# A change to a kernel

A Trainium2 kernel in raw Bass. Each change is traced through the code before it is run; then its result is given, and at the end why.

## The inputs

From the reference program:

~~~python
D_MODEL = 1024
BATCH = 1
SEQ = 256
DEPTH = 2
POOL_GROUPS = 4
POOL_GROUP_DIM = 64
POOL_WINDOWS = (2, 4, 8, 16)
POOL_DIM = POOL_GROUPS * POOL_GROUP_DIM
ATT_HEADS = 8
HEAD_DIM = 64
ATT_DIM = ATT_HEADS * HEAD_DIM
MOBA_BLOCK = 256
MOBA_TOPK = 3
MOBA_Q_CHUNK = 64
ROPE_THETA = 10000.0
SGU_GROUPS = 4
SGU_GROUP_DIM = 64
SGU_DIM = SGU_GROUPS * SGU_GROUP_DIM
SGU_CHUNK = 128
CONV_DIM = 256
CONV_WIDTH = 31
N_BRANCH = 4
FF_DIM = -(-8 * D_MODEL // (3 * 256)) * 256
IN_DIM = POOL_DIM + 3 * ATT_DIM + 2 * SGU_DIM + 2 * CONV_DIM
EPS = 1e-6
NEG = -1e30
kernel_name = 'hybrid_pool_moba_sgu_conv_gated_block'
_drawn_inputs = setup_inputs
def setup_inputs(seed: int = 0) -> dict:
    key = jax.random.key(seed)
    ks = jax.random.split(key, 32)
    L, D = DEPTH, D_MODEL
    def nrm(k, shape, scale):
        return jax.random.normal(k, shape, jnp.float32) * scale
    x = nrm(ks[0], (BATCH, SEQ, D), 1.0)
    positions = (jax.random.randint(ks[1], (BATCH, 1), 0, 1024) + jnp.arange(SEQ)[None, :]).astype(jnp.int32)
    return {
        'x': x,
        'positions': positions,
        'norm_mix_g': 1.0 + nrm(ks[2], (L, D), 0.05),
        'w_in': nrm(ks[3], (L, D, IN_DIM), D ** -0.5),
        'w_gate': nrm(ks[4], (L, D, N_BRANCH * D), D ** -0.5),
        'b_gate': nrm(ks[5], (L, N_BRANCH * D), 0.1),
        'pool_w': nrm(ks[6], (L, POOL_GROUPS, POOL_GROUP_DIM, POOL_GROUP_DIM), POOL_GROUP_DIM ** -0.5),
        'pool_scale': 1.0 + nrm(ks[7], (L, POOL_DIM), 0.1),
        'sgu_norm_g': 1.0 + nrm(ks[8], (L, SGU_DIM), 0.05),
        'sgu_norm_b': nrm(ks[9], (L, SGU_DIM), 0.02),
        'sgu_w': nrm(ks[10], (L, SGU_GROUPS, SGU_CHUNK, SGU_CHUNK), SGU_CHUNK ** -0.5),
        'sgu_b': 1.0 + nrm(ks[11], (L, SGU_GROUPS, SGU_CHUNK), 0.1),
        'conv_w': nrm(ks[12], (L, CONV_WIDTH, CONV_DIM), CONV_WIDTH ** -0.5),
        'conv_b': nrm(ks[13], (L, CONV_DIM), 0.02),
        'conv_norm_g': 1.0 + nrm(ks[14], (L, CONV_DIM), 0.05),
        'conv_norm_b': nrm(ks[15], (L, CONV_DIM), 0.02),
        'w_proj_a': nrm(ks[16], (L, POOL_DIM, D), POOL_DIM ** -0.5),
        'w_proj_b': nrm(ks[17], (L, ATT_DIM, D), ATT_DIM ** -0.5),
        'w_proj_c': nrm(ks[18], (L, SGU_DIM, D), SGU_DIM ** -0.5),
        'w_proj_d': nrm(ks[19], (L, CONV_DIM, D), CONV_DIM ** -0.5),
        'w_o': nrm(ks[20], (L, D, D), D ** -0.5),
        'norm_ffn_g': 1.0 + nrm(ks[21], (L, D), 0.05),
        'w_ffn_in': nrm(ks[22], (L, D, 2 * FF_DIM), D ** -0.5),
        'w_ffn_out': nrm(ks[23], (L, FF_DIM, D), FF_DIM ** -0.5),
        'final_norm_g': 1.0 + nrm(ks[24], (D,), 0.05),
    }
def setup_inputs(seed=0):
    import zlib
    import numpy as np
    out = dict(_drawn_inputs(seed))
    spreads = {}
    factors = {'sgu_norm_g': 3.877,
     'sgu_norm_b': 8.0,
     'conv_b': 3.351,
     'conv_norm_b': 6.914,
     'conv_norm_g': 3.013}
    for name, (base, spread) in spreads.items():
        noise = np.random.default_rng([zlib.crc32(name.encode()), seed]).standard_normal(out[name].shape)
        drawn = base * np.exp(spread * noise) if base else spread * noise
        out[name] = __import__('jax').numpy.asarray(drawn.astype(out[name].dtype))
    for name, factor in factors.items():
        out[name] = (out[name] * factor).astype(out[name].dtype)
    return out
~~~

## The kernel

This version passes the check below. Parts that the changes do not touch are left out, as marked.

~~~python
from contextlib import ExitStack
import numpy as np
import concourse.bass as bass
from concourse import mybir
ALU = mybir.AluOpType
ACT = mybir.ActivationFunctionType
AX = mybir.AxisListType
F32 = mybir.dt.float32
F32R = mybir.dt.float32r
BF16 = mybir.dt.bfloat16
I32 = mybir.dt.int32
P = 128
# ... lines 13 to 15 left out
HEAD_DIM = 64
ROPE_THETA = 10000.0
PAD = 16
RING = 3
UC = 256
W_IN_UNITS = (("q", 256), ("q", 512), ("k", 768), ("k", 1024), ("sgu_v", 2048), ("glu_gate", 2560),
# ... lines 22 to 65 left out
def build(nc, T, out, inv_freq, inv_count):
    L, D, IN_DIM = T["w_in"].shape
    S = T["x"].shape[1]
    FF = T["w_ffn_out"].shape[1]
    KT = D // P
# ... lines 71 to 75 left out
    with ExitStack() as ctx:
        def sb(name, shape, dt=F32):
            return ctx.enter_context(nc.sbuf_tensor(name, shape, dt))
        def sem(name):
            return ctx.enter_context(nc.semaphore(name))
        raw = [sb(f"raw{s}", [P, 8 * UC]) for s in range(RING)]
        w_hi = [sb(f"w_hi{s}", [P, 8 * UC], F32R) for s in range(RING)]
        w_lo = [sb(f"w_lo{s}", [P, 8 * UC], F32R) for s in range(RING)]
        x_res = sb("x_res", [P, KT, S])
        sq = sb("sq", [P, KT, S])
        act2 = sb("act2", [P, KT, 2, S], F32R)
        act_hi, act_lo = act2[:, :, 0, :], act2[:, :, 1, :]
# ... lines 88 to 121 left out
        gain_rows = sb("gain_rows", [2 * L * KT, P])
        gains = sb("gains", [P, 2 * L * KT])
# ... lines 124 to 131 left out
        ident = sb("ident", [P, P])
        ones = sb("ones", [P, P])
        zeros = sb("zeros", [P, P], BF16)
# ... lines 135 to 138 left out
        ifreq = sb("ifreq", [P, 1])
# ... lines 140 to 150 left out
        banks = ctx.enter_context(nc.psum_tensor("bank", [P, 8, 512], F32))
        bank = [banks[:, b, :] for b in range(8)]
        raw_full = [sem(f"raw_full{s}") for s in range(RING)]
        raw_claimed = sem("raw_claimed")
        swap_claimed = sem("swap_claimed")
        hi_ready = [sem(f"hi_ready{s}") for s in range(RING)]
        lo_ready = [sem(f"lo_ready{s}") for s in range(RING)]
# ... lines 158 to 163 stand in the diff
        diag_ready = sem("diag_ready")
        rms_done = sem("rms_done")
        angles_ready = sem("angles_ready")
# ... lines 167 to 173 left out
        ydp_done = sem("ydp_done")
# ... lines 175 to 181 left out
        act_hi_ready = sem("act_hi_ready")
        act_lo_ready = sem("act_lo_ready")
# ... lines 184 to 217 left out
        gain_in = sem("gain_in")
        gains_ready = sem("gains_ready")
        pos_in = sem("pos_in")
# ... lines 221 to 233 stand in the diff
            return t[:, :].rearrange("p (k n) -> p k n", n=D)
        def low(b):
            return bank[b][:, :].rearrange("p (f s) -> p f s", f=2)
# ... lines 237 to 243 left out
        pos_i = gates[:, 8, :].bitcast(I32)
# ... lines 245 to 247 left out
        def _(sp):
            def load(l, slot, use, src, n=UC):
                sp.wait_ge(lo_ready[slot], l * USES + use + 1)
                sp.sem_inc(raw_claimed, 1)
                sp.dma_start(raw[slot][:, :].rearrange("p (k n) -> p k n", n=n), src)\
                    .then_inc(raw_full[slot], 16)
            def swap(l, i):
                sp.wait_ge(bank_free[i], free_at(l, i, f"unit{i}", True))
                sp.sem_inc(swap_claimed, 1)
                src = qk[:, 2 * i:2 * i + 2, :]
                for half in range(2):
                    for head in range(2):
                        a, b = 64 * head + 32 * half, 64 * head + 32 * (1 - half)
                        sp.dma_start(swapped[a:a + 32, 2 * i:2 * i + 2, :], src[b:b + 32, :, :])\
                            .then_inc(swap_in[i], 16)
            def cols(w, l, c0):
                return w[l].rearrange("(k p) n -> p k n", p=P)[:, :, c0:c0 + UC]
            def down(l, r0):
                return T["w_ffn_out"][l].rearrange("(j k p) n -> j p k n", p=P, k=2)[r0]
            def ffn_load(l, kind, j, slot, use):
                if kind == "G":
                    load(l, slot, use, T["w_ffn_in"][l].rearrange("(k p) (h j n) -> h j p k n", p=P, h=2, n=UC)[0, j])
                elif kind == "U":
# ... lines 271 to 279 stand in the diff
                        src = T["w_in"][l].rearrange("(h k p) n -> h p k n", p=P, h=2)
                        load(l, slot, use, src[u - 7, :, :, 1280:1792], n=512)
                    elif u < U_GATE:
                        load(l, slot, use, cols(T["w_in"], l, W_IN_UNITS[u][1]))
                    elif gate_of(u):
                        branch, dp = gate_of(u)
                        load(l, slot, use, cols(T["w_gate"], l, branch * D + dp * UC))
                    elif u in (U_PROJ_A, U_PROJ_C, U_PROJ_D):
                        w = T["w_proj_" + {U_PROJ_A: "a", U_PROJ_C: "c", U_PROJ_D: "d"}[u]]
                        load(l, slot, use, w[l].rearrange("(k p) n -> p k n", p=P), n=D)
                    elif u < U_WO:
                        load(l, slot, use, T["w_proj_b"][l].rearrange("(j k p) n -> j p k n", p=P, k=2)[u - U_PROJ_B],
                             n=D)
                    else:
                        load(l, slot, use, cols(T["w_o"], l, (u - U_WO) * UC))
                ffn_load(l, "G", 0, U_FFN % RING, U_FFN // RING)
                ffn_load(l, "U", 0, (U_FFN + 1) % RING, (U_FFN + 1) // RING)
                with sp.Fori(0, FF_ITERS) as it:
                    for c in range(6):
                        ffn_load(l, "GUO"[c % 3], it * 2 + c // 3 + (c % 3 != 2),
                                 (U_LOOP + c) % RING, it * 2 + (U_LOOP + c) // RING)
                for u in range(U_TAIL, UNITS):
                    c = u - U_TAIL
# ... lines 303 to 309 stand in the diff
                    cs = slice(512 * half, 512 * half + 512)
                    sp.wait_ge(ready, count)
                    sp.dma_start(out[0].rearrange("(t p) d -> t p d", p=P)[t, :, cs], o_nat[:, t, cs])\
                        .then_inc(out_done, 16)
            sp.wait_ge(out_done, 16 * 2 * TT)
        @block.gpsimd
        def _(pool):
            nc.gpsimd.memset(ident[:, :], 0.0).then_inc(pre_const, 1)
            pool.wait_ge(pre_const, 1)
            nc.gpsimd.affine_select(out=ident[:, :], in_=ident[:, :], compare_op=ALU.not_equal, fill=1.0,
                                    base=0, pattern=[[-1, P]], channel_multiplier=1).then_inc(pre_const, 1)
            nc.gpsimd.memset(ones[:, :], 1.0).then_inc(pre_const, 1)
            nc.gpsimd.memset(causal[:, :], 0.0)
            nc.gpsimd.memset(zeros[:, :], 0.0)
            nc.gpsimd.memset(conv_h[:, :, :], 0.0)
            nc.gpsimd.memset(pool_w[:, :, :], 0.0)
            nc.gpsimd.memset(xa[:, :, 0:PAD], 0.0).then_inc(pre_const, 1)
            pool.wait_ge(pre_const, 4)
            nc.gpsimd.tensor_copy(ident16[:, :], ident[:, :])
            nc.gpsimd.affine_select(out=causal[:, :], in_=causal[:, :], compare_op=ALU.is_ge, fill=NEG,
                                    base=0, pattern=[[-1, P]], channel_multiplier=1).then_inc(pre_const, 1)
# ... lines 331 to 338 left out
            magic = 1.5 * 2.0 ** 23
            c1 = 6.28125
# ... lines 341 to 346 stand in the diff
            chain(G.tensor_scalar(turns[:, 1, :], ang[:, 0, :], 1.0 / (2 * np.pi), 0.25, ALU.mult, ALU.add))
            chain(G.tensor_scalar(turns, turns, magic, None, ALU.add))
            chain(G.tensor_scalar(turns, turns, magic, None, ALU.subtract))
            before = ang.to_broadcast([P, 2, S])
            for c in (c1, c2, c3):
                chain(G.tensor_scalar(prod, turns, -c, None, ALU.mult))
# ... lines 353 to 378 left out
            for l in range(L):
# ... lines 380 to 387 left out
                pool.dma_start(ws_nat[:, :, :], T["sgu_w"][l].rearrange("g t s -> t g s")).then_inc(mats_in, 16)
                pool.dma_start(ln_g[:, :], T["sgu_norm_g"][l].partition_broadcast(P)).then_inc(mats_in, 16)
                pool.dma_start(ln_b[:, :], T["sgu_norm_b"][l].partition_broadcast(P)).then_inc(mats_in, 16)
                for g in range(4):
# ... lines 392 to 394 left out
                    pool.dma_start(pool_w[half, g // 2, half], T["pool_w"][l, g]).then_inc(mats_in, 16)
# ... lines 396 to 407 left out
                for g, total in enumerate((s2[:, 0], s4[:, 0], s8, s16)):
                    half = slice(64 * (g % 2), 64 * (g % 2) + 64)
                    link(l, nc.gpsimd.tensor_tensor(pooled[half, g // 2, :], total[half, PAD:E],
                                                    icnt[half, g // 2, :], ALU.mult))
                nc.gpsimd.tensor_tensor(pooled[:, :, :], pooled[:, :, :], xa[:, :, PAD:E], ALU.subtract)\
# ... lines 413 to 416 left out
                nc.gpsimd.tensor_tensor(conv_a[:, 1, :], conv_a[:, 1, :], par[:, cb:cb + 1].to_broadcast([P, S]),
# ... lines 418 to 422 left out
                    m = gates[:, 2 * dp:2 * dp + 2, :].rearrange("p f s -> p (f s)")
                    nc.gpsimd.tensor_tensor(m, m, mtmp[:, i % 2, :], ALU.add).then_inc(madd_done, 1)
# ... lines 425 to 444 stand in the diff
            def split(l, slot, use):
                act.wait_ge(raw_full[slot], (l * USES + use + 1) * 16)
# ... lines 447 to 460 stand in the diff
                b, what = (6, "R1") if n == 0 else (7, "R2")
                act.wait_ge(rms_done, l * 2 + (n + 1))
                copy(rms_b[:, 0, :], bank[b][:, 0:S]).then_inc(bank_free[b], 1)
            def unit_done(l, u):
                act.wait_ge(w_used[u % RING], l * USES + (u // RING + 2))
            def evac(l, u):
                b = u % 4
                if u < 4:
                    unit_done(l, u)
                    copy(qk[:, 2 * u:2 * u + 2, :], low(b)).then_inc(bank_free[b], 1)
                elif u == 4:
                    unit_done(l, u)
                    act.wait_ge(diag_ready, l * 2 + 1)
                    for t in range(TT):
                        last = nc.scalar.activation(zv[:, t, :], low(b)[:, t, :], ACT.Gelu_apprx_tanh,
                                                    scale=rms_t[:, t:t + 1])
# ... lines 477 to 482 left out
                elif u == 5:
                    act.wait_ge(bank_free[b], free_at(l, b, "unit5", True))
                    nc.scalar.activation(glu_t[:, :, :], glu_t[:, :, :], ACT.Tanh, scale=0.5).then_inc(glu_ready, 1)
# ... lines 486 to 488 left out
                elif gate_of(u):
                    branch, dp = gate_of(u)
                    act.wait_ge(bank_free[b], free_at(l, b, f"unit{u}", True))
                    for f in range(2):
                        k = branch * KT + 2 * dp + f
                        last = nc.scalar.activation(gates[:, k, :], gates[:, k, :], ACT.Tanh, scale=0.5,
                                                    bias=half_bg[:, k:k + 1])
                    last.then_inc(gate_ready, 1)
                    if branch == 3:
                        for i in (2, 3) if dp == 3 else (dp - 1,) if dp else ():
                            act.wait_ge(merged_ready, l * 4 + i + 1)
                            copy(y_hi[:, 2 * i:2 * i + 2, :], gates[:, 2 * i:2 * i + 2, :]).then_inc(act_hi_ready, 1)
# ... lines 501 to 507 stand in the diff
                if u == 4:
                    act.wait_ge(par_done, l + 1)
                    copy(par[:, :], bank[6][:, 0:N_ROWS])
                    r0, k = ROWS["b_gate"]
                    nc.scalar.activation(half_bg[:, :], bank[6][:, r0:r0 + k], ACT.Copy, scale=0.5)\
# ... lines 513 to 516 left out
                if u == 7:
                    act.wait_ge(wst_done, l + 1)
                    copy(wsT[:, :, :], bank[6][:, :].rearrange("p (g s) -> p g s", g=4)).then_inc(bank_free[6], 1)
# ... lines 520 to 528 left out
                if u - 1 in ATT:
                    hp = ATT.index(u - 1)
                    act.wait_ge(rden_ready, l * HP + hp + 1)
                    for i in range(2):
                        for q, (a, b) in enumerate(((0, P), (P, 3 * P))):
                            c = 2 * q + i
                            last = nc.scalar.activation(probs[:, i, a:b], probs[:, i, a:b], ACT.Copy,
                                                        scale=rden[:, c:c + 1])
                    last.then_inc(probs_ready, 1)
                if u - 2 in ATT:
                    hp = ATT.index(u - 2)
                    for i in range(2):
                        act.wait_ge(pt_done, l * 2 * HP + 2 * hp + i + 1)
                        copy(probsT[:, i, :], bank[6 + i][:, 0:3 * P]).then_inc(bank_free[6 + i], 1)
                if u - 3 in ATT:
                    hp = ATT.index(u - 3)
                    act.wait_ge(pv_done, l * HP + hp + 1)
                    copy(y_hi[:, 2 + hp, :], bank[6][:, 0:S]).then_inc(yhi_ready, 1)
                if u == 14:
                    act.wait_ge(yc_ready, l + 1)
                    copy(y_hi[:, 6:8, :], yc_f).then_inc(yhi_ready, 1)
                if u == 16:
                    act.wait_ge(pool_done, l + 1)
                    for f in range(2):
                        c = ROWS["pool_scale"][0] + f
                        last = nc.scalar.activation(ya_f[:, f, :], bank[7][:, f * S:(f + 1) * S], ACT.Copy,
                                                    scale=par[:, c:c + 1])
# ... lines 556 to 562 stand in the diff
                        last = nc.scalar.activation(yd_f[:, f, :], bank[5][:, f * S:(f + 1) * S], ACT.Identity,
                                                    scale=par[:, cg:cg + 1], bias=par[:, cb:cb + 1])
# ... lines 565 to 571 stand in the diff
                    square(l, 1, u - U_WO)
            def ffn_corr(l, slot, use, j, up, first=False):
                if not first:
# ... lines 575 to 577 left out
                copy(o[:, 0, :], c[:, 0, :])
                act.wait_ge(w_used[slot], l * USES + (use + 2))
                copy(o[:, 1, :], c[:, 1, :]).then_inc(corr_copied, 1)
            def ffn_silu(l, j):
                act.wait_ge(ffg_ready, l * FF_STEPS + (j + 1))
                nc.scalar.activation(ff_g, ff_g, ACT.Silu).then_inc(silu_done, 1)
# ... lines 584 to 600 stand in the diff
                        split(l, (u + 3) % RING, (u + 3) // RING)
                    evac(l, u)
                    misc(l, u)
                    if urgent:
                        split(l, (u + 3) % RING, (u + 3) // RING)
                ffn_corr(l, U_FFN % RING, U_FFN // RING, 0, False, True)
                split(l, (U_FFN + 3) % RING, (U_FFN + 3) // RING)
# ... lines 608 to 611 left out
                def ffn_unit(l, base_u, use0, it, c):
                    ahead = c + 2
                    split(l, (base_u + ahead) % RING, use0 + ((base_u + ahead) // RING - base_u // RING))
# ... lines 615 to 626 left out
            for n, h in enumerate((0, 2, 1, 3)):
                act.wait_ge(pre_pe, 2 + n)
# ... lines 629 to 631 left out
            for h in (0, 2):
                o = o_nat[:, h // 2, 0:512]
                nc.scalar.activation(o, o, ACT.Copy, scale=st[:, 2 + h // 2:3 + h // 2]).then_inc(pre_act, 1)
        @block.tensor
        def _(pe):
# ... lines 637 to 640 left out
            def weights(l, slot, use):
                pe.wait_ge(lo_ready[slot], l * USES + use + 2)
            def bank_wait(l, b, what):
                pe.wait_ge(bank_free[b], free_at(l, b, what))
            def unit(l, slot, b, a_hi=act_hi, a_lo=act_lo):
# ... lines 646 to 651 left out
                last.then_inc(w_used[slot], 1)
            def unit_pair(slot, b, i, a_hi=act_hi, a_lo=act_lo):
                hi, lo = kview(w_hi[slot]), kview(w_lo[slot])
                for f in range(2):
                    fs = slice(f * P, f * P + P)
                    for k in (2 * i, 2 * i + 1):
                        last = mm3(low(b)[:, f, :], hi[:, k, fs], lo[:, k, fs], a_hi[:, k, :], a_lo[:, k, :],
                                   k == 0 and f == 0, k == KT - 1, skip=True)
                return last
            def unit_early(slot, b, ready):
                for i in range(KT // 2):
                    pe.wait_ge(act_lo_ready, ready + (i + 1))
                    last = unit_pair(slot, b, i)
                last.then_inc(w_used[slot], 1)
            def unit_natural(slot, b):
# ... lines 667 to 674 left out
                last.then_inc(w_used[slot], 1)
            def unit_v(slot, half):
# ... lines 677 to 684 left out
                last.then_inc(w_used[slot], 1)
# ... lines 686 to 693 left out
            def unit_rows(slot, b0, hi_in, lo_in, first, last_k, done=None, order=range(4), free=None):
# ... lines 695 to 705 left out
                last.then_inc(w_used[slot], 1)
# ... lines 707 to 721 left out
            def misc(l, u):
# ... lines 723 to 792 left out
                if u == 21:
                    bank_wait(l, 5, "cT1")
                    pe.wait_ge(conv_tap, l * CW + CW)
                    pe.wait_ge(conv_tap2, l * (CW + 1) + (CW + 1))
                    for t in range(TT):
                        for f in range(2):
# ... lines 799 to 805 stand in the diff
                        for f in range(2):
                            last = nc.tensor.transpose(bank[5][:, f * S + t * P:f * S + (t + 1) * P],
                                                       conv_n[:, t, f * P:(f + 1) * P], ident[:, :])
                    last.then_inc(ct2_done, 1)
            def ffn_in(l, slot, use, b, j):
                weights(l, slot, use)
                pe.wait_ge(bank_free[b], l * len(BANKS[b]) + (j + (FFN_FROM[b] + 1)))
                ffn_half(slot, b, 0, range(KT)).then_inc(half_done, 1)
                ffn_half(slot, b, 1, range(KT)).then_inc(w_used[slot], 1)
            def ffn_out(l, slot, use, even, j, last_unit=False):
                weights(l, slot, use)
                pe.wait_ge(fflo_ready, l * FF_STEPS + (j + 1))
                e = 0 if even else 1
                unit_rows(slot, 4, [ff_hi[:, e, k, :] for k in range(2)], [ff_lo[:, e, k, :] for k in range(2)],
                          False, last_unit, done=ydp_done if last_unit else None)
            def proj(l, u):
                which, k0, b0, ready = {U_PROJ_A: ("A", 0, 0, 1), U_PROJ_C: ("C", 6, 4, 1), U_PROJ_B: ("B", 2, 0, 2),
                                        U_PROJ_B + 1: ("B", 4, 0, 2), U_PROJ_D: ("D", 8, 4, 3)}[u]
                pe.wait_ge(ylo_ready, l * 3 + ready)
                first, complete = u != U_PROJ_B + 1, u != U_PROJ_B
# ... lines 826 to 847 stand in the diff
                            bank_wait(l, V_BANK[t], f"unit{7 + t}")
                    elif u != 8 and (u < U_PROJ_A or u >= U_GATE_D):
                        bank_wait(l, u % 4, f"unit{u}")
                    if u == 0:
                        unit_early(u % RING, u % 4, l * 12)
                    elif u < N_IN and W_IN_UNITS[u][0] in ("v0", "v1"):
                        unit_v(u % RING, u - 7)
                    elif u < N_IN and W_IN_UNITS[u][0] == "sgu_v":
# ... lines 856 to 860 left out
                    misc(l, u)
                for i in range(2):
# ... lines 863 to 865 left out
                    for k in range(2):
                        if i == 0:
                            pe.wait_ge(act_lo_ready, l * 12 + (4 + k + 1))
                        unit_pair(u % RING, i, k, y_hi, y_lo)
                for k in (2, 3):
                    pe.wait_ge(act_lo_ready, l * 12 + (4 + k + 1))
                    for i in range(2):
                        slot = (U_WO + i) % RING
                        last = unit_pair(slot, i, k, y_hi, y_lo)
                        if k == 3:
                            last.then_inc(w_used[slot], 1)
                for i in (2, 3):
                    u = U_WO + i
                    weights(l, u % RING, u // RING)
# ... lines 880 to 886 stand in the diff
                    if i == 3:
                        norm_stat(l, 1)
                    for f in range(2):
                        last = ffn_half(slot, 0, f, (2 * i, 2 * i + 1))
                        if f == 0 and i == 3:
# ... lines 892 to 898 stand in the diff
                ffn_half(slot, 2, 1, range(KT)).then_inc(w_used[slot], 1)
                for b in range(4, 8):
                    pe.wait_ge(bank_free[b], free_at(l, b, {4: "stat2", 7: "R2"}.get(b, "D"), True))
                    nc.tensor.matmul(bank[b][:, 0:1], zeros[:, 0:P], zeros[:, 0:1], start=True, stop=False,
# ... lines 903 to 911 left out
                ffn_pair(l, U_TAIL, U_TAIL // RING, FF_ITERS)
                u = UNITS - 1
# ... lines 914 to 920 stand in the diff
                                               ident[:, :])
                last.then_inc(pre_pe, 1)
        @block.vector
        def _(dve):
            dve.sem_inc(lo_ready[0], 1)
# ... lines 926 to 938 left out
            def rsqrt(l, o, v, tmp, bits):
                link(l, V.tensor_scalar(bits, v.bitcast(I32), 1, None, ALU.logical_shift_right))
                link(l, V.tensor_scalar(v, v, -0.5, None, ALU.mult))
                link(l, V.tensor_scalar(o.bitcast(I32), bits, -1.0, float(0x5F3759DF), ALU.mult, ALU.add))
                for _ in range(3):
                    link(l, V.tensor_tensor(tmp, o, o, ALU.mult))
                    link(l, V.tensor_tensor(tmp, tmp, v, ALU.mult))
                    link(l, V.scalar_tensor_tensor(o, tmp, 1.5, o, ALU.add, ALU.mult))
            def split(l, slot, use):
                dve.wait_ge(hi_ready[slot], l * USES + use + 1)
                V.tensor_tensor(w_lo[slot][:, :], raw[slot][:, :], w_hi[slot][:, :].bitcast(F32), ALU.subtract)\
                    .then_inc(lo_ready[slot], 1)
            def x_update(l, n, i):
                xv = x_res[:, 2 * i:2 * i + 2, :]
                if n == 0:
                    V.tensor_tensor(xv, low(4 + i), xv, ALU.add).then_inc(x_ready, 1)
                else:
# ... lines 956 to 962 stand in the diff
                dve.wait_ge(act_hi_ready, l * 12 + (8 * n + i + 1))
                for f in range(2):
                    k = 2 * i + f
                    last = V.scalar_tensor_tensor(act_lo[:, k, :], x_res[:, k, :],
                                                  gains[:, l * KT + n * L * KT + k:l * KT + n * L * KT + k + 1],
                                                  act_hi[:, k, :].bitcast(F32), ALU.mult, ALU.subtract)
                last.then_inc(act_lo_ready, 1)
            def square_sum(l, n, i):
                dve.wait_ge(sq_done, l * 8 + (4 * n + i + 1))
                link(l, V.tensor_tensor(sq[:, 0:2, :], sq[:, 0:2, :], sq[:, 2 * i:2 * i + 2, :], ALU.add))
                if i == 3:
                    V.tensor_tensor(sq[:, 0, :], sq[:, 0, :], sq[:, 1, :], ALU.add).then_inc(ssum_ready, 1)
            def norm_scale(l, n):
                b, what = (7, "stat1") if n == 0 else (4, "stat2")
                dve.wait_ge(stat_done, l * 2 + (n + 1))
                V.tensor_scalar(st[:, 0:2], bank[b][:, 0:2], 1.0 / D, EPS, ALU.mult, ALU.add).then_inc(bank_free[b], 1)
# ... lines 979 to 985 left out
            def unit_done(l, u):
                dve.wait_ge(w_used[u % RING], l * USES + (u // RING + 2))
            def lo_of(o_lo, src, o_hi, count, l):
                dve.wait_ge(yhi_ready, l * 7 + count)
                return V.tensor_tensor(o_lo, src, o_hi.bitcast(F32), ALU.subtract)
            def conv_taps(l, w0, w1):
                for w in range(w0, w1):
                    c = ROWS["conv_w"][0] + 2 * w
                    src = conv_h[:, 0, 32 - (CW - 1) + w:32 - (CW - 1) + w + S]
                    if w == 0:
                        cb = ROWS["conv_b"][0]
                        ins = V.tensor_scalar(conv_a[:, 0, :], src, par[:, c:c + 1], par[:, cb:cb + 1],
                                              ALU.mult, ALU.add)
                    else:
                        dve.wait_ge(conv_tap, l * CW + w)
                        ins = V.scalar_tensor_tensor(conv_a[:, 0, :], src, par[:, c:c + 1], conv_a[:, 0, :],
# ... lines 1002 to 1009 stand in the diff
                        link(l, V.tensor_tensor(cos_r[:, :, :], cos_r[:, :, :], rms_b[:, :, :], ALU.mult))
                        link(l, V.tensor_tensor(sin_r[:, :, :], sin_r[:, :, :], rms_b[:, :, :], ALU.mult))
                    r, dst = swapped[:, 2 * i:2 * i + 2, :], qk[:, 2 * i:2 * i + 2, :]
                    dve.wait_ge(swap_in[i], l * 64 + 64)
                    V.tensor_tensor(r, r, sin_r[:, :, :].to_broadcast([P, 2, S]), ALU.mult)
                    link(l, V.tensor_tensor(dst, dst, cos_r[:, :, :].to_broadcast([P, 2, S]), ALU.mult))
# ... lines 1016 to 1019 left out
                if u == 6:
                    dve.wait_ge(glu_ready, l + 1)
                    link(l, V.tensor_scalar(glu_t[:, :, :], glu_t[:, :, :], 0.5, 0.5, ALU.mult, ALU.add))
                    link(l, V.tensor_tensor(glu_t[:, :, :], glu_t[:, :, :], rms_b[:, :, :].to_broadcast([P, 2, S]),
# ... lines 1024 to 1039 left out
                if u == 8:
# ... lines 1041 to 1053 left out
                    V.tensor_tensor(zv[:, :, :], zv[:, :, :],
                                    ln_b[:, :].unsqueeze(1).to_broadcast([P, TT, 256]), ALU.add).then_inc(vn_ready, 1)
                if u in ATT:
# ... lines 1057 to 1062 left out
                    V.tensor_scalar(nmx[:, :], mx[:, :], -SCALE, None, ALU.mult).then_inc(nmx_ready, 1)
# ... lines 1064 to 1068 left out
                if u == 13:
# ... lines 1070 to 1077 left out
                    V.tensor_tensor(yc_f, yc_f, zu[:, :, :], ALU.mult).then_inc(yc_ready, 1)
# ... lines 1079 to 1092 left out
                if u == 21:
# ... lines 1094 to 1099 left out
                    link(l, V.tensor_scalar(st[:, 8:10], mv[:, :, 1], EPS, None, ALU.add))
                    rsqrt(l, st[:, 10:12], st[:, 8:10], st[:, 12:14], ist[:, 2:4])
                    for t in range(TT):
# ... lines 1103 to 1113 stand in the diff
                    conv_taps(l, w0, w0 + TAPS[u])
            def gated(which, dp, b, o):
                k = {"A": 0, "B": 1, "C": 2, "D": 3}[which] * KT + 2 * dp
                return V.scalar_tensor_tensor(o, gates[:, k:k + 2, :], 1.0, low(b), ALU.add, ALU.mult)
            def merge(l, u):
                if u in (U_PROJ_A, U_PROJ_C, U_PROJ_B + 1):
# ... lines 1120 to 1122 left out
                    for i, dp in enumerate(ORDER_A if which == "A" else range(4)):
# ... lines 1124 to 1166 left out
            def merged_lo(l, i):
                dve.wait_ge(act_hi_ready, l * 12 + (4 + i + 1))
                V.tensor_tensor(y_lo[:, 2 * i:2 * i + 2, :], gates[:, 2 * i:2 * i + 2, :],
                                y_hi[:, 2 * i:2 * i + 2, :].bitcast(F32), ALU.subtract).then_inc(act_lo_ready, 1)
            def ffn_gate(l, slot, use, j):
                dve.wait_ge(w_used[slot], l * USES + (use + 2))
# ... lines 1173 to 1175 left out
                V.tensor_tensor(ff_g, ff_g, rms_b[:, :, :].to_broadcast([P, 2, S]), ALU.mult).then_inc(ffg_ready, 1)
            def ffn_up(l, slot, use, j, first=False):
                dve.wait_ge(silu_done, l * FF_STEPS + (j + 1))
                V.tensor_tensor(ff_g, ff_g, rms_b[:, :, :].to_broadcast([P, 2, S]), ALU.mult).then_inc(ffs_ready, 1)
                dve.wait_ge(w_used[slot], l * USES + (use + 2))
# ... lines 1181 to 1186 left out
                V.tensor_tensor(ff_a, ff_g, ff_u, ALU.mult).then_inc(ffa_ready, 1)
            def ffn_lo(l, even, j):
                e = 0 if even else 1
# ... lines 1190 to 1213 stand in the diff
                    misc(l, u)
                    merge(l, u)
                    if u == U_FFN - 1:
                        norm_scale(l, 1)
                    if not U_GATE_D <= u < U_WO - 1:
                        split(l, (u + 3) % RING, (u + 3) // RING)
                split(l, (U_FFN + 3) % RING, (U_FFN + 3) // RING)
# ... lines 1221 to 1224 left out
                def ffn_unit(l, base_u, use0, it, c):
                    ahead = c + 2
                    split(l, (base_u + ahead) % RING, use0 + ((base_u + ahead) // RING - base_u // RING))
# ... lines 1228 to 1242 left out
            for i in range(4):
                y_wait(L, i)
# ... lines 1245 to 1254 left out
            for h in (1, 3):
                V.scalar_tensor_tensor(o_nat[:, h // 2, 512:1024], bank[h][:, :], st[:, 2 + h // 2:3 + h // 2],
                                       g_fin[:, 512:1024], ALU.mult, ALU.mult).then_inc(pre_dve, 1)
# ... lines 1258 to 1260 left out
def kernel(**inputs):
# ... lines 1262 to 1266 left out
    arrays, T = {}, {}
    for name in _INS:
        a = _np.ascontiguousarray(inputs[name])
        arrays[f"in_{name}"] = a
        T[name] = nc.dram_tensor(f"in_{name}", a.shape, _mybir.dt.from_np(a.dtype), kind="ExternalInput").ap()
    S = inputs["x"].shape[1]
    half = HEAD_DIM // 2
    freq = (1.0 / (_np.float32(ROPE_THETA) ** (_np.arange(half, dtype=_np.float32) / half))).astype(_np.float32)
    consts = {
        "inv_freq": _np.tile(_np.concatenate([-freq, freq]), P // HEAD_DIM).reshape(P, 1),
# ... lines 1277 to 1287 left out
~~~

## The check

Each version is built for the chip and then run in the instruction-level simulator with its race detector on. The run must end, and the outputs must be finite and agree with the reference within bounds. A version can fail by a data race, a semaphore race, a deadlock, NaN or inf, wrong values, a read of memory that it has not written, or a refusal by the build. The simulator fills memory that was never written with NaN and refuses most reads of bytes that still belong to an earlier tile.

## Change 1, to the kernel above

~~~diff
--- before.py
+++ after.py
@@ -158,6 +158,10 @@
         w_used = [sem(f"w_used{s}") for s in range(RING)]
         bank_free = [sem(f"bank_free{b}") for b in range(8)]
         x_ready = sem("x_ready")
+        quarter_in = [[sem(f"quarter_in{u}{i}") for i in range(3)] for u in range(2)]
+        quarter_hi = [sem(f"quarter_hi{u}") for u in range(2)]
+        quarter_lo = [sem(f"quarter_lo{u}") for u in range(2)]
+        xt_done = sem("xt_done")
         sq_done = sem("sq_done")
         ssum_ready = sem("ssum_ready")
         stat_done = sem("stat_done")
@@ -221,13 +225,14 @@
         icnt_in = sem("icnt_in")
         gfin_in = sem("gfin_in")
         pre_const = sem("pre_const")
-        pre_x0 = sem("pre_x0")
         pre_dve = sem("pre_dve")
         pre_act = sem("pre_act")
         pre_pe = sem("pre_pe")
         out_done = sem("out_done")
         def free_at(l, b, what, after=False):
             return l * len(BANKS[b]) + (BANKS[b].index(what) + (2 if after else 1))
+        def x_at(l, n, i):
+            return l * 8 + 4 * n + i - 3
         def kview(t):
             return t[:, :].rearrange("p (k n) -> p k n", n=UC)
         def wide(t):
@@ -271,9 +276,19 @@
                     load(l, slot, use, T["w_ffn_in"][l].rearrange("(k p) (h j n) -> h j p k n", p=P, h=2, n=UC)[1, j])
                 else:
                     load(l, slot, use, down(l, j), n=D)
+            for i, name in enumerate(("norm_mix_g", "norm_ffn_g")):
+                sp.dma_start(gain_rows[i * L * KT:(i + 1) * L * KT, :], T[name].rearrange("l (r p) -> (l r) p", p=P))\
+                    .then_inc(gain_in, 16)
+            for u in range(2):
+                for i in range(4):
+                    sp.dma_start(kview(raw[u])[:, 2 * i:2 * i + 2, :],
+                                 cols(T["w_in"], 0, W_IN_UNITS[u][1])[:, 2 * i:2 * i + 2, :])\
+                        .then_inc(quarter_in[u][i] if i < 3 else raw_full[u], 16)
             for l in range(L):
                 for u in range(U_FFN):
                     slot, use = u % RING, u // RING
+                    if l == 0 and u < 2:
+                        continue
                     if 6 <= u <= 9:
                         swap(l, u - 6)
                     if u < U_GATE and W_IN_UNITS[u][0] in ("v0", "v1"):
@@ -303,7 +318,7 @@
                     kind = "GUO"[c % 3] if u < UNITS - 1 else "O"
                     j = J_TAIL + c // 3 - (kind == "O") if u < UNITS - 1 else FF_STEPS - 1
                     ffn_load(l, kind, j, u % RING, u // RING)
-            sp.wait_ge(x_ready, 8 * L)
+            sp.wait_ge(x_ready, x_at(L, 0, -1))
             sp.dma_start(g_fin, T["final_norm_g"].partition_broadcast(P)).then_inc(gfin_in, 16)
             for t in range(TT):
                 for half, (ready, count) in enumerate(((pre_act, 5 + t), (pre_dve, PRE_DVE_OUT + t + 1))):
@@ -341,6 +356,7 @@
             c2 = float(np.float32(np.round((2 * np.pi - c1) * 2 ** 20) / 2 ** 20))
             c3 = float(np.float32(2 * np.pi - c1 - c2))
             pool.wait_ge(pos_in, 16 * 2)
+            pool.wait_ge(act_lo_ready, 4)
             chain(G.tensor_copy(posf[:, 0, :], pos_i))
             chain(G.tensor_tensor(ang[:, 0, :], posf[:, 0, :], ifreq[:, 0:1].to_broadcast([P, S]), ALU.mult))
             G.tensor_scalar(turns[:, 0, :], ang[:, 0, :], 1.0 / (2 * np.pi), None, ALU.mult)
@@ -425,20 +441,17 @@
             assert n[0] == L * POOL_CHAIN_PER_LAYER
         @block.scalar
         def _(act):
-            act.dma_start(pos_i, T["positions"].to_broadcast([P, S])).then_inc(pos_in, 16)
-            act.dma_start(ifreq[:, :], inv_freq).then_inc(pos_in, 16)
-            for i, name in enumerate(("norm_mix_g", "norm_ffn_g")):
-                act.dma_start(gain_rows[i * L * KT:(i + 1) * L * KT, :], T[name].rearrange("l (r p) -> (l r) p", p=P))\
-                    .then_inc(gain_in, 16)
             for i in range(4):
                 cs = slice(i * 2 * P, (i + 1) * 2 * P)
                 act.dma_start(x_nat[:, :, cs], T["x"][0].rearrange("(t p) d -> p t d", p=P)[:, :, cs])\
                     .then_inc(x_in[i], 16)
+            act.dma_start(pos_i, T["positions"].to_broadcast([P, S])).then_inc(pos_in, 16)
+            act.dma_start(ifreq[:, :], inv_freq).then_inc(pos_in, 16)
             for s in (1, 2):
                 act.sem_inc(lo_ready[s], 1)
             for s in range(RING):
                 act.sem_inc(w_used[s], 1)
-            for b in range(8):
+            for b in range(4):
                 act.sem_inc(bank_free[b], 1)
             def copy(o, i):
                 return nc.scalar.activation(o, i, ACT.Copy)
@@ -447,14 +460,14 @@
                 act.wait_ge(w_used[slot], l * USES + use + 1)
                 copy(w_hi[slot][:, :], raw[slot][:, :]).then_inc(hi_ready[slot], 1)
             def xg_hi(l, n, i):
-                act.wait_ge(x_ready, l * 8 + (4 * n + i + 1))
+                act.wait_ge(x_ready, x_at(l, n, i))
                 for f in range(2):
                     k = 2 * i + f
                     last = nc.scalar.activation(act_hi[:, k, :], x_res[:, k, :], ACT.Copy,
                                                 scale=gains[:, l * KT + n * L * KT + k:l * KT + n * L * KT + k + 1])
                 last.then_inc(act_hi_ready, 1)
             def square(l, n, i):
-                act.wait_ge(x_ready, l * 8 + (4 * n + i + 1))
+                act.wait_ge(x_ready, x_at(l, n, i))
                 nc.scalar.activation(sq[:, 2 * i:2 * i + 2, :], x_res[:, 2 * i:2 * i + 2, :], ACT.Square)\
                     .then_inc(sq_done, 1)
             def rms_copy(l, n):
@@ -501,7 +514,7 @@
                 elif U_WO <= u < U_FFN:
                     xg_hi(l, 1, u - U_WO)
             def misc(l, u):
-                if u == 1:
+                if u == (3 if l == 0 else 1):
                     act.wait_ge(angles_ready, 1)
                     nc.scalar.activation(sin_r[:, 0, :], angles[:, 0, :], ACT.Sin)
                     nc.scalar.activation(cos_r[:, 0, :], angles[:, 1, :], ACT.Sin).then_inc(table_ready, 1)
@@ -556,7 +569,7 @@
                     last.then_inc(bank_free[7], 1)
                     act.wait_ge(bank_free[7], free_at(l, 7, "pool", True))
                     copy(y_hi[:, 0:2, :], ya_f).then_inc(yhi_ready, 1)
-                if u == 23:
+                if u == 22:
                     act.wait_ge(ct2_done, l + 1)
                     for f in range(2):
                         cg, cb = ROWS["conv_norm_g"][0] + f, ROWS["conv_norm_b"][0] + f
@@ -565,7 +578,7 @@
                     last.then_inc(bank_free[5], 1)
                     act.wait_ge(bank_free[5], free_at(l, 5, "cT2", True))
                     nc.scalar.activation(swish_t[:, :, :], yd_f[:, :, :], ACT.Tanh, scale=0.5).then_inc(swish_ready, 1)
-                if u == 25:
+                if u == 24:
                     act.wait_ge(yd_ready, l + 1)
                     copy(y_hi[:, 8:10, :], yd_f[:, :, :]).then_inc(yhi_ready, 1)
                 if U_WO <= u < U_FFN:
@@ -584,17 +597,41 @@
             def ffn_hi(l, even, j):
                 act.wait_ge(ffa_ready, l * FF_STEPS + (j + 1))
                 copy(ff_hi[:, 0 if even else 1, :, :], ff_a).then_inc(ffhi_ready, 1)
+            def quarter(u, i):
+                act.wait_ge(quarter_in[u][i] if i < 3 else raw_full[u], 16)
+                act.wait_ge(w_used[u], 1)
+                copy(kview(w_hi[u])[:, 2 * i:2 * i + 2, :], kview(raw[u])[:, 2 * i:2 * i + 2, :])\
+                    .then_inc(quarter_hi[u] if i < 3 else hi_ready[u], 1)
+            def first_x(i):
+                act.wait_ge(xt_done, i + 1)
+                for f in range(2):
+                    k = 2 * i + f
+                    last = nc.scalar.activation(act_hi[:, k, :], low(4 + i)[:, f, :], ACT.Copy, scale=gains[:, k:k + 1])
+                last.then_inc(act_hi_ready, 1)
+            act.wait_ge(gains_ready, 1)
+            for i in range(4):
+                quarter(0, i)
+                first_x(i)
+            for i in range(4):
+                quarter(1, i)
+            for i in range(4):
+                nc.scalar.activation(sq[:, 2 * i:2 * i + 2, :], low(4 + i), ACT.Square).then_inc(sq_done, 1)
+            split(0, 2, 0)
+            for i in (3, 2, 1, 0):
+                act.wait_ge(act_lo_ready, i + 1)
+                copy(x_res[:, 2 * i:2 * i + 2, :], low(4 + i)).then_inc(bank_free[4 + i], 1)
             for l in range(L):
-                split(l, 0, 0)
-                xg_hi(l, 0, 0)
-                square(l, 0, 0)
-                xg_hi(l, 0, 1)
-                split(l, 1, 0)
-                xg_hi(l, 0, 2)
-                xg_hi(l, 0, 3)
-                for i in range(1, 4):
-                    square(l, 0, i)
-                split(l, 2, 0)
+                if l > 0:
+                    split(l, 0, 0)
+                    xg_hi(l, 0, 0)
+                    square(l, 0, 0)
+                    xg_hi(l, 0, 1)
+                    split(l, 1, 0)
+                    xg_hi(l, 0, 2)
+                    xg_hi(l, 0, 3)
+                    for i in range(1, 4):
+                        square(l, 0, i)
+                    split(l, 2, 0)
                 for u in range(U_FFN):
                     urgent = u in (U_WO - 1, U_FFN - 1)
                     if not urgent:
@@ -799,7 +836,7 @@
                             last = nc.tensor.transpose(bank[5][:, t * 256 + f * P:t * 256 + (f + 1) * P],
                                                        conv_a[:, f, t * P:(t + 1) * P], ident[:, :])
                     last.then_inc(ct1_done, 1)
-                if u == 23:
+                if u == 22:
                     bank_wait(l, 5, "cT2")
                     pe.wait_ge(bank_free[5], free_at(l, 5, "cT1", True))
                     for t in range(TT):
@@ -826,22 +863,49 @@
                 unit_rows(u % RING, b0, [y_hi[:, k0 + k, :] for k in range(2)], [y_lo[:, k0 + k, :] for k in range(2)],
                           first, complete, done=pj_done if complete and which != "D" else None,
                           order=ORDER_A if which == "A" else range(4), free=(l, which) if first else None)
-            pe.wait_ge(pre_const, 3)
-            pe.wait_ge(gain_in, 16 * 2)
-            nc.tensor.transpose(bank[0][:, 0:2 * L * KT], gain_rows[:, :], ident[0:2 * L * KT, 0:2 * L * KT])\
-                .then_inc(pre_pe, 1)
-            for i in range(4):
+            def warm(n):
+                for _ in range(n):
+                    nc.tensor.matmul(bank[3][:, 0:P], zeros[:, :], zeros[:, :], start=True, stop=True)
+            def first_x(i):
                 pe.wait_ge(x_in[i], 16)
                 for f in range(2):
                     for t in range(TT):
                         k = 2 * i + f
                         last = nc.tensor.transpose(low(4 + i)[:, f, t * P:(t + 1) * P], x_nat[:, t, k * P:(k + 1) * P],
                                                    ident[:, :])
-                last.then_inc(ydp_done, 1)
+                last.then_inc(xt_done, 1)
+            def quarter(u, i):
+                if i < 3:
+                    pe.wait_ge(quarter_lo[u], i + 1)
+                else:
+                    weights(0, u, 0)
+                return unit_pair(u, u, i)
+            pe.wait_ge(pre_const, 4)
+            warm(16)
+            pe.wait_ge(gain_in, 16 * 2)
+            nc.tensor.transpose(bank[0][:, 0:2 * L * KT], gain_rows[:, :], ident[0:2 * L * KT, 0:2 * L * KT])\
+                .then_inc(pre_pe, 1)
+            warm(8)
+            first_x(0)
+            first_x(1)
             pe.wait_ge(gains_ready, 1)
+            warm(8)
+            for i in range(4):
+                pe.wait_ge(act_lo_ready, i + 1)
+                last = quarter(0, i)
+                if i < 2:
+                    first_x(2 + i)
+            last.then_inc(w_used[0], 1)
             pe.wait_ge(pre_const, 5)
             for l in range(L):
                 for u in range(U_WO):
+                    if l == 0 and u < 2:
+                        if u == 1:
+                            for i in range(4):
+                                last = quarter(1, i)
+                            last.then_inc(w_used[1], 1)
+                            misc(l, u)
+                        continue
                     weights(l, u % RING, u // RING)
                     if u == 7:
                         for t in range(TT):
@@ -880,7 +944,7 @@
                     pe.wait_ge(bank_free[i], free_at(l, i, f"unit{U_GATE_D + i}", True))
                     unit(l, u % RING, i, y_hi, y_lo)
                 slot = U_FFN % RING
-                pe.wait_ge(x_ready, l * 8 + 6)
+                pe.wait_ge(x_ready, x_at(l, 1, 1))
                 weights(l, slot, U_FFN // RING)
                 for i in range(KT // 2):
                     pe.wait_ge(act_lo_ready, l * 12 + (8 + i + 1))
@@ -892,7 +956,7 @@
                             last.then_inc(half_done, 1)
                 last.then_inc(w_used[slot], 1)
                 slot = (U_FFN + 1) % RING
-                pe.wait_ge(x_ready, l * 8 + 8)
+                pe.wait_ge(x_ready, x_at(l, 1, 3))
                 weights(l, slot, (U_FFN + 1) // RING)
                 ffn_half(slot, 2, 0, range(KT)).then_inc(half_done, 1)
                 norm_rms(l, 1)
@@ -914,7 +978,7 @@
                 ffn_out(l, u % RING, u // RING, True, FF_STEPS - 1, last_unit=True)
             for n, h in enumerate((0, 2, 1, 3)):
                 if n % 2 == 0:
-                    pe.wait_ge(x_ready, 8 * L + (2 if n == 0 else 4))
+                    pe.wait_ge(x_ready, x_at(L, 0, 1 if n == 0 else 3))
                 for c in range(4):
                     k = 4 * (h % 2) + c
                     last = nc.tensor.transpose(bank[h][:, c * P:(c + 1) * P], x_res[:, k, (h // 2) * P:(h // 2 + 1) * P],
@@ -956,7 +1020,7 @@
                     V.scalar_tensor_tensor(xv, low(i), 0.5, xv, ALU.mult, ALU.add).then_inc(x_ready, 1)
             def y_wait(l, i):
                 if i < 3:
-                    dve.wait_ge(ydp_done, l * 3 + (i + 2))
+                    dve.wait_ge(ydp_done, (l - 1) * 3 + (i + 1))
                 else:
                     dve.wait_ge(w_used[(UNITS - 1) % RING], l * USES + 1)
             def xg_lo(l, n, i):
@@ -1002,8 +1066,9 @@
                                                      ALU.mult, ALU.add)
                     ins.then_inc(conv_tap, 1)
             def misc(l, u):
-                if 3 <= u <= 6:
-                    i = u - 3
+                rope = 4 if l == 0 else 3
+                if rope <= u < rope + 4:
+                    i = u - rope
                     if i == 0:
                         dve.wait_ge(bank_free[6], free_at(l, 6, "R1", True))
                         dve.wait_ge(table_ready, l + 1)
@@ -1103,11 +1168,11 @@
                         last = V.tensor_scalar(conv_n[:, t, :], nat[:, t, :], mv[:, t, 0:1], st[:, 10 + t:11 + t],
                                                ALU.subtract, ALU.mult)
                     last.then_inc(bank_free[5], 1)
-                if u == 24:
+                if u == 23:
                     dve.wait_ge(swish_ready, l + 1)
                     link(l, V.tensor_scalar(swish_t[:, :, :], swish_t[:, :, :], 0.5, 0.5, ALU.mult, ALU.add))
                     V.tensor_tensor(yd_f[:, :, :], yd_f[:, :, :], swish_t[:, :, :], ALU.mult).then_inc(yd_ready, 1)
-                if u == 26:
+                if u == 25:
                     lo_of(y_lo[:, 8:10, :], yd_f[:, :, :], y_hi[:, 8:10, :], 7, l).then_inc(ylo_ready, 1)
                 if u in TAPS:
                     w0 = sum(TAPS[v] for v in TAPS if v < u)
@@ -1190,24 +1255,46 @@
                 dve.wait_ge(ffhi_ready, l * FF_STEPS + (j + 1))
                 V.tensor_tensor(ff_lo[:, e, :, :], ff_a, ff_hi[:, e, :, :].bitcast(F32), ALU.subtract)\
                     .then_inc(fflo_ready, 1)
-            V.memset(x_res[:, :, :], 0.0).then_inc(pre_x0, 1)
-            dve.wait_ge(pre_x0, 1)
             dve.wait_ge(pre_pe, 1)
             V.tensor_copy(gains[:, :], bank[0][:, 0:2 * L * KT]).then_inc(gains_ready, 1)
             dve.wait_ge(gains_ready, 1)
+            def quarter(u, i):
+                if i < 3:
+                    dve.wait_ge(quarter_hi[u], i + 1)
+                else:
+                    dve.wait_ge(hi_ready[u], 1)
+                ks = slice(2 * i, 2 * i + 2)
+                V.tensor_tensor(kview(w_lo[u])[:, ks, :], kview(raw[u])[:, ks, :], kview(w_hi[u])[:, ks, :].bitcast(F32),
+                                ALU.subtract).then_inc(quarter_lo[u] if i < 3 else lo_ready[u], 1)
+            def first_x(i):
+                dve.wait_ge(act_hi_ready, i + 1)
+                for f in range(2):
+                    k = 2 * i + f
+                    last = V.scalar_tensor_tensor(act_lo[:, k, :], low(4 + i)[:, f, :], gains[:, k:k + 1],
+                                                  act_hi[:, k, :].bitcast(F32), ALU.mult, ALU.subtract)
+                last.then_inc(act_lo_ready, 1)
+            for i in range(4):
+                quarter(0, i)
+                first_x(i)
+            for i in range(4):
+                quarter(1, i)
             dve.wait_ge(pre_const, 5)
+            for i in range(1, 4):
+                square_sum(0, 0, i)
+            split(0, 2, 0)
             for l in range(L):
-                split(l, 0, 0)
-                for i in range(4):
-                    y_wait(l, i)
-                    x_update(l, 0, i)
-                    if i >= 1:
-                        xg_lo(l, 0, i - 1)
-                xg_lo(l, 0, 3)
-                split(l, 1, 0)
-                for i in range(1, 4):
-                    square_sum(l, 0, i)
-                split(l, 2, 0)
+                if l > 0:
+                    split(l, 0, 0)
+                    for i in range(4):
+                        y_wait(l, i)
+                        x_update(l, 0, i)
+                        if i >= 1:
+                            xg_lo(l, 0, i - 1)
+                    xg_lo(l, 0, 3)
+                    split(l, 1, 0)
+                    for i in range(1, 4):
+                        square_sum(l, 0, i)
+                    split(l, 2, 0)
                 for u in range(U_FFN):
                     if u == 1:
                         norm_scale(l, 0)
~~~

### Trace

1. Hunks in order.
- Semaphores: adds `quarter_in`, `quarter_hi`, `quarter_lo`, `xt_done`; drops `pre_x0`; adds `x_at` = old target minus 4.
- SP: issues the gain rows and four DMAs each for units 0 and 1 into `raw[0]`, `raw[1]`; skips those units in the loop; final `x_ready` target altered.
- Pool: waits `act_lo_ready` 4 before the angle chain.
- ACT: DMA order; `bank_free` seeds only banks 0 to 3; new prologue; Sin moved to u=3 for layer 0; conv norm moved from 23/25 to 22/24.
- PE: warm matmuls in bank 3, transposes into banks 4..7 moved into `first_x`, quarter units, cT2 moved to 22.
- DVE: `x_res` memset and layer 0 `x_update` removed, quarters added, rope at 4..7 in layer 0, conv steps at 23 and 25, `y_wait` targets.

2. Startup cycle? PE waits `pre_const` 4 and `gain_in` 32, then increments `pre_pe`. DVE waits `pre_pe` 1 and gives `gains_ready`. ACT waits for that, then runs quarter(0,0) and first_x(0). The latter needs `xt_done` 1, which PE gives before its own `gains_ready` wait. DVE quarter(0,0) needs `quarter_hi[0]` 1, and its first_x(0) needs `act_hi_ready` 1. PE quarter(0,0) needs `act_lo_ready` 1 and `quarter_lo[0]` 1, then transposes chunk 2. ACT first_x(2) needs `xt_done` 3, which depends on that. Chunk 3 follows PE quarter(0,1). For i=3, PE needs `lo_ready[0]` 2: one from `dve.sem_inc`, one from DVE quarter(0,3). The chain moves.

3. Raw ring. For i<3 each DMA has its own semaphore; i=3 uses `raw_full[u]`, reaching 16. The Trainium skill's DMA page warns about two in-flight DMAs sharing a count, and here no data wait shares one below its total (`gain_in` is awaited at 32). The next load into `raw[0]` is u=3, use 1, waiting `lo_ready[0]` >= 2. That comes from DVE's last quarter, behind its earlier quarters and ACT's hi copies. Slot 1 is seeded by ACT before its first hi copy, so `lo_ready[1]` 2 means quarter(1,3). `raw_full[0]` next reaches 32, matching `(use + 1) * 16`.

4. `raw_claimed` loses two increments. No printed line waits on it; the unseen lines are not guessed at.

5. Are zeros and ones written before use? Pool memsets zeros before the `xa` memset that makes `pre_const` 4, and each core works in order, so PE's wait on 4 covers `zeros` and `ident`. The warm matmul is bf16 by bf16 into fp32 PSUM, which is legal. Bank 3 is first used for real by unit 3, by the same engine with a start.

6. Bank 0: the gain transpose is read by DVE; PE waits `gains_ready` before quarter(0,0) starts there. Start is set only at k=0, f=0. The f=1 columns find clear bits and overwrite. Transposes in between go to banks 6 and 7, so no bits of bank 0 are cleared. Units 0 and 1 skip their bank wait, but bank 1 is fresh and bank 0 is covered by the `gains_ready` wait.

7. Banks 4..7: who reads, and when may PE reuse them? ACT reads for act_hi, DVE reads for act_lo, ACT reads for sq, then ACT copies to `x_res` after `act_lo_ready` i+1 and increments `bank_free[4+i]`. That replaces the seed of 1, so totals match, and the first user (index 0) waits for 1. The release therefore follows both engines' reads. Whether `norm_stat` calls the bank wait is in left-out lines.

8. Are ACT's Square on `low(4 + i)` and DVE's first_x(i) ordered? ACT runs quarter(1,0..3) and then the squares, with no wait on `act_lo_ready`. DVE first_x(3) on bank 7 could overlap the square of bank 7 if DVE lags. Both are reads, so no bytes conflict. The PSUM page says read against read in one bank collides on silicon.

9. Would the check refuse it? In the passing kernel, `ffn_in` increments `half_done` after the first half and PE goes on writing the second half, while ACT's `ffn_corr` copies half 0 before its `w_used` wait. Lines 575 to 577 are left out, but if the halves share a bank, this shape suggests same-bank accesses to disjoint bytes are accepted. In time, ACT has four 512-element copies plus three squares before bank 7, while DVE has about one quarter and one first_x left. Overlap is unlikely. This stays as a residual risk.

10. `x_ready`: the first increment is now layer 0, n=1, i=0; x_at(0,1,0)=1. Layer 1, n=0, i=0 gives 5, after four. The end gives x_at(L,0,-1)=8L-4 and x_at(L,0,1)=8L-2, matching the old values less 4. `ydp_done` lost its four initial increments: layer 1, i=0 waited 5 and now waits 1. Consistent.

11. `x_res` without the memset: ACT's copies write all eight chunks. The first DVE use is layer 0, n=1, long after ACT work that DVE has waited for. The value is x itself, where zero plus x stood before.

12. Statistics: `sq_done` reaches 4 from the prologue squares, DVE sums 1..3 and gives `ssum_ready`. PE runs misc for u=1 but skips misc for u=0 in layer 0. Whether misc has a u=0 branch is in left-out lines; DVE's first `norm_scale` is at u=1, which fits a u=1 branch.

13. Rope one unit later: ACT gives `table_ready` at u=3, DVE asks at u=4. DVE rope i=3 at u=7 needs swap 3, which SP issues before load 9. DVE has done split(9) at u=6, so swap 3 was issued. SP's `bank_free[3]` needs only evac(0,3). No cycle. Pool's angle chain waits `act_lo_ready` 4, which needs nothing from pool beyond `pre_const` 4.

14. Conv tail: PE at 22 needs cT1 freed by DVE at 21; ACT at 22 needs `ct2_done`; DVE 23 needs `swish_ready`; ACT 24 needs `yd_ready`; DVE 25 needs `yhi_ready` 7. Each waits on something no later in program order, and bank 5 is freed earlier than before.

15. Weighing: counts, seeds and orders agree. The riskiest access is the ACT square of banks 4..7 beside DVE's read, both reads. Reuse of those banks is closed by `act.wait_ge(act_lo_ready, i + 1)` with the copy's `bank_free` increment. The hidden `norm_stat` and misc(0,0) remain as doubts. The forecast is a pass, with a bank conflict as the second possibility.

Verdict before the run: it passes the check (chance of passing: 80 in 100).

### Result

The version failed with a data race.

~~~text
PsumBankConflict: PSUM bank conflict (core 0): Activation READ(bank) and the earlier DVE READ(bank) both use PSUM bank 6, partitions 0-31, and nothing orders them: the earlier instruction is DVE instruction #10 and engine Activation is only synchronized with DVE instructions through #7.
Prior Instruction I-7123 : DVE TensorScalarPtr out=[dt.float32r@act2_set+2816:[[4096, 128], [1, 256]]] in=[dt.float32@bank_set+3328:[[4096, 128], [1, 256]], dt.float32@gains_set+5:[[32, 128], [1, 1]], dt.float32@act2_set+2560:[[4096, 128], [1, 256]]] op0=AluOpType.mult reverse0=False op1=AluOpType.subtract reverse1=False apply_transpose=False is_tensor_scalar_addr=False is_scalar_tensor_tensor=True is_tensor_tensor_scan=False negate_second_output=False  update:S[act_lo_ready]++1
Current Instruction I-980 : ACT Activation out=[dt.float32@sq_set+1024:[[2048, 128], [1, 512]]] in=[dt.float32@bank_set+3072:[[4096, 128], [1, 512]], 0, 1, 0] func=ActivationFunctionType.Square  update:S[sq_done]++1
Prior Instruction Traceback:
  File 
~~~

## Trying a fix

Step 8 found this: ACT's `Square` (I-980) reads bank 6, i = 2, unordered after DVE #10 (I-7123), the `act_lo` write with k = 5. ACT is synchronized through #7 only, the end of `first_x(1)`. Each square needs its chunk's `act_lo_ready`; bank 7 has the same slip.

~~~diff
--- before.py
+++ after.py
@@ -616,4 +616,5 @@
                 quarter(1, i)
             for i in range(4):
+                act.wait_ge(act_lo_ready, i + 1)
                 nc.scalar.activation(sq[:, 2 * i:2 * i + 2, :], low(4 + i), ACT.Square).then_inc(sq_done, 1)
             split(0, 2, 0)
~~~

With `act_lo_ready` at i + 1, both DVE reads of bank 4 + i are finished before the square starts. No cycle arises: DVE reaches `first_x(3)` with only `quarter_hi[0]`, `hi_ready[0]` and `act_hi_ready`, all given earlier by ACT, and asks for `sq_done` later. No count changes. The later copies were already ordered. What remains is a second fault behind this early stop, such as a left-out use of `raw_claimed` or a branch of `misc(0, 0)`. Chance of passing: 82 in 100.

The patched version passed the check.

The run confirms that a wait before each square clears the conflict and that no second fault stops the check; the patched version was not run on a chip. The patch cures the fault and gives up the overlap of the squares of banks 6 and 7 with DVE's reads.

"Each square needs its chunk's `act_lo_ready`" is too wide: those of banks 4 and 5 were ordered through PE. The forecast's "with only" omits `dve.wait_ge(pre_pe, 1)`, met before ACT passes `gains_ready`. Its doubts about `raw_claimed` and `misc(0, 0)` were guesses at left-out lines.

## Why change 1 failed

The deciding rule is on the PSUM page of the Trainium skill: two engines on one bank and quadrant must be ordered, reads included. Before the change `square` read `x_res` in SBUF after `x_ready`, and of the two engines DVE alone read banks 4 to 7 there, in `x_update`.

The page measured ScalarE-read with VectorE-read raising `PSUM_COLLISION`, with wrong data. A chip is therefore exposed whenever the two overlap; how often this schedule overlaps was not run.

The trace in hindsight. Step 8 found the missing order and even recalled that read against read collides. Step 9 then dismissed it. It took acceptance of same-bank accesses from `ffn_corr`, though neither the memory behind `c` nor the wait in front of its first copy is printed there. It then used instruction counts as timing, and a likely time gap is no ordering.

Step 8 also named only bank 7. ACT's last `xt_done` wait is for 4, and PE issues that transpose after its `act_lo_ready` wait with i=1. Following that path would have shown bank 6 open as well, and met first.

Step 15 ranked the right access as riskiest but treated "both reads" as harmless. The wait it cites closes reuse of the banks, not the squares, which run before that wait. The patched version adds the same wait in front of the squares.

To carry over. When a change lets two of TensorE, ScalarE and VectorE access one PSUM bank and quadrant, follow the semaphores for every pair of their accesses, reads against reads included, and do not accept estimated timing as an order.
